# Start-up of the first input projection: x loads, transposes, weight splits and matmul order rearranged

A Trainium2 kernel in Tile, reviewed for correctness before it was run.

## The reference

~~~python
import math
import jax, jax.numpy as jnp
from jax import lax
import numpy as np
D_MODEL = 2048
BATCH = 1
SEQ = 256
DEPTH = 1
MIX_WIDTH = D_MODEL
SSM_WIDTH = MIX_WIDTH // 2
SSM_GROUP = 16
SSM_GROUPS = SSM_WIDTH // SSM_GROUP
SSM_STATE = 64
SGU_WIDTH = MIX_WIDTH - SSM_WIDTH
SGU_HEADS = 8
SGU_HEAD_DIM = SGU_WIDTH // SGU_HEADS
SGU_CHUNK = 128
IN_WIDTH = SSM_WIDTH + 2 * SGU_WIDTH
D_FF = 4 * D_MODEL
EPS = 1e-6
DT_MIN = 1e-3
DT_MAX = 1e-1
kernel_name = "hymba_style_s5_sgu_hybrid_layer"
def rmsnorm(x, g):
    xf = x.astype(jnp.float32)
    xf = xf * lax.rsqrt(jnp.mean(xf * xf, axis=-1, keepdims=True) + EPS)
    return (xf * g.astype(jnp.float32)).astype(x.dtype)
def layernorm(x, g, b):
    xf = x.astype(jnp.float32)
    mu = jnp.mean(xf, axis=-1, keepdims=True)
    var = jnp.mean(jnp.square(xf - mu), axis=-1, keepdims=True)
    y = (xf - mu) * lax.rsqrt(var + EPS) * g.astype(jnp.float32) + b.astype(jnp.float32)
    return y.astype(x.dtype)
def _scan_combine(left, right):
    a_l, b_l = left
    a_r, b_r = right
    return a_l * a_r, a_r * b_l + b_r
def s5_mixer(u, a_re, a_im, b_re, b_im, c_re, c_im, d, log_dt, glu_w, glu_b):
    dtype = u.dtype
    bsz, seq, _ = u.shape
    uf = u.astype(jnp.float32).reshape(bsz, seq, SSM_GROUPS, SSM_GROUP)
    lam = lax.complex(a_re.astype(jnp.float32), a_im.astype(jnp.float32))
    dt = jnp.exp(log_dt.astype(jnp.float32))[:, None]
    a_bar = jnp.exp(lam * dt)
    b_mat = lax.complex(b_re.astype(jnp.float32), b_im.astype(jnp.float32))
    b_bar = ((a_bar - 1.0) / lam)[..., None] * b_mat
    bu = jnp.einsum('bsgh,gph->bsgp', uf.astype(jnp.complex64), b_bar)
    a_seq = jnp.broadcast_to(a_bar, bu.shape)
    _, states = lax.associative_scan(_scan_combine, (a_seq, bu), axis=1)
    c_mat = lax.complex(c_re.astype(jnp.float32), c_im.astype(jnp.float32))
    y = jnp.einsum('bsgp,ghp->bsgh', states, c_mat).real + d.astype(jnp.float32) * uf
    y = jax.nn.gelu(y.reshape(bsz, seq, SSM_WIDTH))
    gate = jax.nn.sigmoid(y @ glu_w.astype(jnp.float32) + glu_b.astype(jnp.float32))
    return (y * gate).astype(dtype)
def sgu_mixer(z, ln_g, ln_b, w_s, b_s):
    bsz, seq, _ = z.shape
    u, v = jnp.split(jax.nn.gelu(z), 2, axis=-1)
    v = layernorm(v, ln_g, ln_b)
    v = v.reshape(bsz, seq // SGU_CHUNK, SGU_CHUNK, SGU_HEADS, SGU_HEAD_DIM)
    causal = jnp.tril(jnp.ones((SGU_CHUNK, SGU_CHUNK), dtype=bool))
    w = jnp.where(causal[None], w_s, jnp.zeros_like(w_s))
    mixed = jnp.einsum('hts,bcshd->bcthd', w, v) + b_s.T[:, :, None]
    return u * mixed.reshape(bsz, seq, SGU_WIDTH)
def setup_inputs(seed: int = 0) -> dict:
    key = jax.random.key(seed)
    ks = jax.random.split(key, 24)
    L = DEPTH
    G, P, H = SSM_GROUPS, SSM_STATE, SSM_GROUP
    f32 = jnp.float32
    nrm = lambda k, shape: jax.random.normal(k, shape, f32)
    x = nrm(ks[0], (BATCH, SEQ, D_MODEL))
    norm_mix_g = 1.0 + 0.02 * nrm(ks[1], (L, D_MODEL))
    w_in = nrm(ks[2], (L, D_MODEL, IN_WIDTH)) * D_MODEL ** -0.5
    n = jnp.arange(P, dtype=f32)
    ssm_a_re = -0.5 + 0.01 * nrm(ks[3], (L, G, P))
    ssm_a_im = math.pi * n + 0.01 * nrm(ks[4], (L, G, P))
    ssm_b_re = nrm(ks[5], (L, G, P, H)) * (2.0 * H) ** -0.5
    ssm_b_im = nrm(ks[6], (L, G, P, H)) * (2.0 * H) ** -0.5
    ssm_c_re = nrm(ks[7], (L, G, H, P)) * (2.0 * P) ** -0.5
    ssm_c_im = nrm(ks[8], (L, G, H, P)) * (2.0 * P) ** -0.5
    ssm_d = nrm(ks[9], (L, G, H))
    ssm_log_dt = jax.random.uniform(ks[10], (L, G), f32, math.log(DT_MIN), math.log(DT_MAX))
    ssm_glu_w = nrm(ks[11], (L, SSM_WIDTH, SSM_WIDTH)) * SSM_WIDTH ** -0.5
    ssm_glu_b = 0.01 * nrm(ks[12], (L, SSM_WIDTH))
    sgu_ln_g = 1.0 + 0.02 * nrm(ks[13], (L, SGU_WIDTH))
    sgu_ln_b = 0.01 * nrm(ks[14], (L, SGU_WIDTH))
    sgu_w = nrm(ks[15], (L, SGU_HEADS, SGU_CHUNK, SGU_CHUNK)) * 0.5 * SGU_CHUNK ** -0.5
    sgu_b = 1.0 + 0.01 * nrm(ks[16], (L, SGU_HEADS, SGU_CHUNK))
    out_norm_ssm_g = 1.0 + 0.02 * nrm(ks[17], (L, SSM_WIDTH))
    out_norm_sgu_g = 1.0 + 0.02 * nrm(ks[18], (L, SGU_WIDTH))
    w_out = nrm(ks[19], (L, MIX_WIDTH, D_MODEL)) * MIX_WIDTH ** -0.5
    norm_mlp_g = 1.0 + 0.02 * nrm(ks[20], (L, D_MODEL))
    w_up = nrm(ks[21], (L, D_MODEL, D_FF)) * D_MODEL ** -0.5
    w_down = nrm(ks[22], (L, D_FF, D_MODEL)) * D_FF ** -0.5
    norm_final_g = 1.0 + 0.02 * nrm(ks[23], (D_MODEL,))
    return {"x": x, "norm_mix_g": norm_mix_g, "w_in": w_in,
            "ssm_a_re": ssm_a_re, "ssm_a_im": ssm_a_im,
            "ssm_b_re": ssm_b_re, "ssm_b_im": ssm_b_im,
            "ssm_c_re": ssm_c_re, "ssm_c_im": ssm_c_im,
            "ssm_d": ssm_d, "ssm_log_dt": ssm_log_dt,
            "ssm_glu_w": ssm_glu_w, "ssm_glu_b": ssm_glu_b,
            "sgu_ln_g": sgu_ln_g, "sgu_ln_b": sgu_ln_b,
            "sgu_w": sgu_w, "sgu_b": sgu_b,
            "out_norm_ssm_g": out_norm_ssm_g, "out_norm_sgu_g": out_norm_sgu_g,
            "w_out": w_out, "norm_mlp_g": norm_mlp_g,
            "w_up": w_up, "w_down": w_down, "norm_final_g": norm_final_g}
def reference(x, norm_mix_g, w_in, ssm_a_re, ssm_a_im, ssm_b_re, ssm_b_im,
              ssm_c_re, ssm_c_im, ssm_d, ssm_log_dt, ssm_glu_w, ssm_glu_b,
              sgu_ln_g, sgu_ln_b, sgu_w, sgu_b, out_norm_ssm_g, out_norm_sgu_g,
              w_out, norm_mlp_g, w_up, w_down, norm_final_g):
    for l in range(DEPTH):
        h = rmsnorm(x, norm_mix_g[l])
        z = h @ w_in[l]
        z_ssm = z[..., :SSM_WIDTH]
        z_sgu = z[..., SSM_WIDTH:]
        y_ssm = s5_mixer(z_ssm, ssm_a_re[l], ssm_a_im[l], ssm_b_re[l], ssm_b_im[l],
                         ssm_c_re[l], ssm_c_im[l], ssm_d[l], ssm_log_dt[l],
                         ssm_glu_w[l], ssm_glu_b[l])
        y_sgu = sgu_mixer(z_sgu, sgu_ln_g[l], sgu_ln_b[l], sgu_w[l], sgu_b[l])
        mixed = jnp.concatenate([rmsnorm(y_ssm, out_norm_ssm_g[l]),
                                 rmsnorm(y_sgu, out_norm_sgu_g[l])], axis=-1)
        x = x + mixed @ w_out[l]
        h = rmsnorm(x, norm_mlp_g[l])
        x = x + jnp.square(jax.nn.relu(h @ w_up[l])) @ w_down[l]
    return rmsnorm(x, norm_final_g)
_first_inputs = setup_inputs
def setup_inputs(seed=0):
    import zlib
    import numpy as np
    out = dict(_first_inputs(seed))
    spreads = {}
    factors = {'norm_mix_g': 3.306,
     'ssm_a_re': 200.0,
     'ssm_glu_b': 26.255,
     'sgu_ln_g': 200.0,
     'sgu_ln_b': 200.0,
     'sgu_b': 200.0,
     'out_norm_ssm_g': 73.544,
     'out_norm_sgu_g': 74.47,
     'norm_mlp_g': 14.008,
     'norm_final_g': 23.884,
     'ssm_a_im': 16.409,
     'ssm_b_re': 29.752,
     'ssm_b_im': 29.144,
     'ssm_c_re': 29.352,
     'ssm_c_im': 29.611,
     'ssm_log_dt': 17.353}
    for name, (base, spread) in spreads.items():
        noise = np.random.default_rng([zlib.crc32(name.encode()), seed]).standard_normal(out[name].shape)
        drawn = base * np.exp(spread * noise) if base else spread * noise
        out[name] = __import__('jax').numpy.asarray(drawn.astype(out[name].dtype))
    for name, factor in factors.items():
        out[name] = (out[name] * factor).astype(out[name].dtype)
    return out
_narrow_inputs = setup_inputs
def setup_inputs(seed=0):
    out = dict(_narrow_inputs(seed))
    wider = {'sgu_ln_g': 11.5,
     'sgu_ln_b': 12.0,
     'sgu_b': 8.83,
     'out_norm_ssm_g': 4.01,
     'out_norm_sgu_g': 4.0,
     'norm_final_g': 3.25}
    for name, times in wider.items():
        mean = out[name].mean()
        out[name] = (mean + times * (out[name] - mean)).astype(out[name].dtype)
    return out
_drawn_inputs = setup_inputs
def setup_inputs(seed=0):
    import zlib
    import numpy as np
    out = dict(_drawn_inputs(seed))
    spreads = {}
    factors = {}
    for name, (base, spread) in spreads.items():
        noise = np.random.default_rng([zlib.crc32(name.encode()), seed]).standard_normal(out[name].shape)
        drawn = base * np.exp(spread * noise) if base else spread * noise
        out[name] = __import__('jax').numpy.asarray(drawn.astype(out[name].dtype))
    for name, factor in factors.items():
        out[name] = (out[name] * factor).astype(out[name].dtype)
    return out
~~~

## The kernel before

This version passed the check below.

Parts that the change does not touch are left out, as marked.

~~~python
import math
from contextlib import ExitStack, nullcontext
import concourse.bass as bass
import concourse.tile as tile
from concourse import mybir
from concourse.masks import make_identity
from concourse._compat import with_exitstack
F32 = mybir.dt.float32
F32R = mybir.dt.float32r
I32 = mybir.dt.int32
BF16 = mybir.dt.bfloat16
AF = mybir.ActivationFunctionType
ALU = mybir.AluOpType
AX = mybir.AxisListType
PSUM = bass.MemoryType.PSUM
P = 128
D = 2048
S = 256
DFF = 8192
W1024 = 1024
NPAIR = 32
ROUNDS = 4
RP = NPAIR // ROUNDS
T4 = 4
NC4 = S // T4
EPS = 1e-6
MAGIC = 12582912.0
TWO_PI = 2.0 * math.pi
Z_PACE, PACE = 1.8, 4
WARMUPS = 8
def _split3(v):
    import struct
    def top(x, bits):
        m, e = math.frexp(x)
        return math.ldexp(math.floor(m * (1 << bits)) / (1 << bits), e)
    def f32(x):
        return struct.unpack("f", struct.pack("f", x))[0]
    a = top(v, 11)
    b = top(v - a, 11)
    return a, b, f32(v - a - b)
@with_exitstack
def hybrid_layer_kernel(
    ctx: ExitStack,
    tc: tile.TileContext,
    x, norm_mix_g, w_in, a_re, a_im, b_re, b_im, c_re, c_im, ssm_d, log_dt, glu_w, glu_b,
    ln_g, ln_b, sgu_w, sgu_b, ong_ssm, ong_sgu, w_out, norm_mlp_g, w_up, w_down, norm_final_g,
    out,
):
    nc = tc.nc
    V, A, T, G = nc.vector, nc.scalar, nc.tensor, nc.gpsimd
# ... lines 51 to 54 left out
    const = ctx.enter_context(tc.tile_pool(name="const", bufs=1))
    apool = ctx.enter_context(tc.tile_pool(name="apool", bufs=1))
    blkp = ctx.enter_context(tc.tile_pool(name="blkp", bufs=4))
    dpool = ctx.enter_context(tc.tile_pool(name="dpool", bufs=1, space=bass.MemoryType.DRAM))
    psa = ctx.enter_context(tc.tile_pool(name="psa", bufs=4, space=PSUM))
    wp1 = ctx.enter_context(tc.tile_pool(name="wp1", bufs=3))
    tmpool = ctx.enter_context(tc.tile_pool(name="tmpool", bufs=2))
    front = ExitStack()
    psx = front.enter_context(tc.tile_pool(name="psx", bufs=1, space=PSUM))
    pss_ = front.enter_context(tc.tile_pool(name="pss", bufs=3, space=PSUM))
    sp = front.enter_context(tc.tile_pool(name="ssmp", bufs=1))
    uid = [0]
    def nm(s):
        uid[0] += 1
        return f"{s}_{uid[0]}"
    def blk(shape, dt=F32, name="blk"):
        return blkp.tile(shape, dt, tag="blk", name=nm(name))
    acc_pools = [psa]
    def acc(shape, name="acc"):
        acc_pools.append(acc_pools.pop(0))
        return acc_pools[-1].tile(shape, F32, tag="acc", name=nm(name))
    def aux(shape, name="aux"):
        return psx.tile(shape, F32, tag="aux", name=nm(name))
    def sx(shape, name="sx"):
        return pss_.tile(shape, F32, tag="sx", name=nm(name))
    def sq2k(shape, tag, bufs, name=None):
        return sp.tile(shape, F32, tag=tag, bufs=bufs, name=nm(name or tag))
    def tmpm(shape, dt=F32, name="tmpm"):
        return tmpool.tile(shape, dt, tag="tmpm", name=nm(name))
    def tmp(shape, name="tmp"):
        return sq2k(shape, "tmp", 4, name)
    def split(hi, lo, src):
        A.activation(hi, src, AF.Copy)
        V.tensor_sub(lo, src, hi.bitcast(F32))
    bg = []
    debt = [-8.0]
    def pump(d):
        debt[0] += d
        while bg and debt[0] > 0:
            try:
                with tc.high_priority(offset=0):
                    c = next(bg[0])
                debt[0] -= c[0] + 0.4 * c[1] + 1 * c[2]
            except StopIteration:
                bg.pop(0)
    def drain_bg():
        while bg:
            pump(1e9)
    fences = []
    def fence(ins):
        fences[:] = [ins.ins] * 4
    def behind():
        return tc.issue_after(fences.pop()) if fences else nullcontext()
    KS = 2
    stream = {"pool": wp1, "fine": True, "kd": 2, "raw": 4, "d": 0.0}
    hooks = []
    def wparts(w, k0, nk, c0, places=None):
        wp, kd = stream["pool"], stream["kd"]
        for q in range(0, nk, kd):
            raw = wp.tile([P, kd, 512], F32, tag="raw", bufs=stream["raw"], name=nm("raw"))
            r0_ = (k0 + q) * P
            fine = stream.pop("fine", False)
            step = 1 if fine else kd
            for s in range(0, kd, step):
                nc.sync.dma_start(
                    raw[:, s : s + step],
                    w[r0_ + s * P : r0_ + (s + step) * P, c0 : c0 + 512].rearrange("(k p) c -> p k c", p=P),
                )
                if fine and s == 0:
                    hooks.pop(0)()
            if hooks:
                hooks.pop(0)()
            for s in range(0, kd, KS):
                if places:
                    hi, lo = places[(q + s) // KS]
                else:
                    hi = wp.tile([P, KS, 512], F32R, tag="whi", bufs=3, name=nm("whi"))
                    lo = wp.tile([P, KS, 512], F32R, tag="wlo", bufs=3, name=nm("wlo"))
                if fine:
                    for kk in range(KS):
                        split(hi[:, kk], lo[:, kk], raw[:, s + kk])
                else:
                    split(hi, lo, raw[:, s : s + KS])
                yield q + s, hi, lo
    def block_A(w, k0, nk, c0, act):
        banks = [acc([P, 2, S], "accA") for _ in range(2)]
        for kp0, hi, lo in wparts(w, k0, nk, c0):
            for m in range(4):
                o = banks[m // 2][:, m % 2]
                ms = slice(m * P, m * P + P)
                for kk in range(KS):
                    kp = kp0 + kk
                    xh, xl = act(kp)
                    first = kp == 0 and m % 2 == 0
                    with behind():
                        T.matmul(o, hi[:, kk, ms], xh, start=first, stop=False, skip_group_check=True)
                    T.matmul(o, hi[:, kk, ms], xl, start=False, stop=False, skip_group_check=True)
                    T.matmul(o, lo[:, kk, ms], xh, start=False, stop=(kp == nk - 1), skip_group_check=True)
                pump(stream["d"] / 4)
        return banks
    def block_A2(w, k0, nk, c0, act):
        banks = [acc([P, 2, S], "accA") for _ in range(4)]
        for kp0, hi, lo in wparts(w, k0, nk, c0):
            for m in range(4):
                o = banks[m]
                ms = slice(m * P, m * P + P)
                for kk in range(KS):
                    kp = kp0 + kk
                    xhl = act(kp)
                    T.matmul(o, hi[:, kk, ms], xhl, start=(kp == 0), stop=False, skip_group_check=True)
                    T.matmul(
                        o[:, 1], lo[:, kk, ms], xhl[:, 0], start=False, stop=(kp == nk - 1),
                        skip_group_check=True,
                    )
        return banks
    def block_B(w, k0, nk, c0, act):
        banks = [acc([P, 512], "accB") for _ in range(2)]
        for kp0, hi, lo in wparts(w, k0, nk, c0):
            for t in range(2):
                ts_ = slice(t * P, t * P + P)
                for kk in range(KS):
                    kp = kp0 + kk
                    xh, xl = act(kp)
                    with behind():
                        T.matmul(banks[t], xh[:, ts_], hi[:, kk], start=(kp == 0), stop=False)
                    T.matmul(banks[t], xh[:, ts_], lo[:, kk], start=False, stop=False)
                    T.matmul(banks[t], xl[:, ts_], hi[:, kk], start=False, stop=(kp == nk - 1))
                    pump(stream["d"] / 4)
        return banks
    xin = [blk([P, D], name="xin") for _ in range(2)]
    gnat = const.tile([16, P], F32, name="gnat")
    vnat = blk([40, P], name="vnat")
    anat = tmp([64, P], "anat")
    ldt_all = tmp([P, 64], "ldt_all")
    dnat = tmp([32, 4, 32], "dnat")
    def load_x(c, n=512):
        cs_ = slice(c, c + n)
        for t in range(2):
            nc.sync.dma_start(xin[t][:, cs_], x[t * P : (t + 1) * P, cs_])
    def load_small():
        nc.sync.dma_start(anat[0:32, :], a_re[0].rearrange("(q g) p -> q (g p)", g=2))
        nc.sync.dma_start(anat[32:64, :], a_im[0].rearrange("(q g) p -> q (g p)", g=2))
        nc.sync.dma_start(ldt_all, log_dt[0].partition_broadcast(P))
    def load_vecs():
        r0 = 0
        for v in (norm_mlp_g, ong_ssm, ong_sgu, glu_b):
            n = v.shape[1] // P
            nc.sync.dma_start(vnat[r0 : r0 + n, :], v[0].rearrange("(k p) -> k p", p=P))
            r0 += n
    nc.sync.dma_start(gnat, norm_mix_g[0].rearrange("(k p) -> k p", p=P))
    load_x(0, 256)
    ident = const.tile([P, P], F32, name="ident")
    make_identity(nc, ident)
    onesm = const.tile([P, P], F32, name="onesm")
    V.memset(onesm, 1.0)
    ones = onesm[:, 0:1]
    halfpi = const.tile([P, 1], F32, name="halfpi")
    V.memset(halfpi, math.pi / 2)
    eps_c = const.tile([P, 1], F32, name="eps_c")
    V.memset(eps_c, EPS)
    warm = const.tile([P, 1], F32, name="warm")
    A.activation(warm, eps_c, AF.Sin)
    vecs = const.tile([P, 56], F32, name="vecs")
    g_mix, g_mlp = vecs[:, 0:16], vecs[:, 16:32]
    g_ssm, g_sgu, gb = vecs[:, 32:40], vecs[:, 40:48], vecs[:, 48:56]
    def rstd_newton(dst, ss, scale, n):
        m = const.tile([P, n], F32, name=nm("rn_m"))
        t1 = const.tile([P, n], F32, name=nm("rn_t"))
        V.tensor_scalar(m, ss, scale, EPS, ALU.mult, ALU.add)
        V.tensor_scalar(dst.bitcast(I32), m.bitcast(I32), 1, None, ALU.logical_shift_right)
        V.tensor_scalar(dst.bitcast(I32), dst.bitcast(I32), -1, 0x5F3759DF, ALU.mult, ALU.add)
        for _ in range(3):
            V.tensor_tensor(t1, dst, dst, ALU.mult)
            V.scalar_tensor_tensor(t1, t1, -0.5, m, ALU.mult, ALU.mult)
            V.scalar_tensor_tensor(dst, t1, 1.5, dst, ALU.add, ALU.mult)
    def rstd_sqrt(dst, ss, scale, n):
        m = const.tile([P, n], F32, name=nm("rq_m"))
        t1 = const.tile([P, n], F32, name=nm("rq_t"))
        A.activation(dst, ss, AF.Sqrt, scale=scale, bias=eps_c)
        V.tensor_scalar(m, ss, scale, EPS, ALU.mult, ALU.add)
        V.reciprocal(dst, dst)
        V.tensor_tensor(t1, dst, dst, ALU.mult)
        V.scalar_tensor_tensor(t1, t1, -0.5, m, ALU.mult, ALU.mult)
        V.scalar_tensor_tensor(dst, t1, 1.5, dst, ALU.add, ALU.mult)
    pwarm = sx([P, P], "pwarm")
    for i in range(WARMUPS):
        T.matmul(pwarm, onesm, onesm, start=True, stop=True)
    def prep_vecs(dst, nat, n):
        pv = aux([P, n], "pv")
        T.transpose(pv, nat, ident[:n, :n])
        V.tensor_copy(dst, pv)
    xT = apool.tile([P, 16, 2, S], F32R, tag="xT", name="xT")
    ssx = const.tile([P, 2, 4], F32, name="ssx")
    rsx = const.tile([P, 2], F32, name="rsx")
    rsB = const.tile([P, S], F32, name="rsB")
    def prep_x(i):
        pt = acc([P, 2, S], "ptx")
        for kk in range(2):
            k = 2 * i + kk
            for t in range(2):
                T.transpose(pt[:, kk, t * P : (t + 1) * P], xin[t][:, k * P : (k + 1) * P], ident)
        for kk in range(2):
            k = 2 * i + kk
            xins[i] = A.activation(xT[:, k, 0], pt[:, kk], AF.Copy, scale=g_mix[:, k : k + 1])
            V.scalar_tensor_tensor(
                xT[:, k, 1], pt[:, kk], g_mix[:, k : k + 1], xT[:, k, 0].bitcast(F32),
                ALU.mult, ALU.subtract,
            )
    xins = {}
    def x_stats(j):
        with tc.issue_after(xins[2 * j + 1].ins):
            for t in range(2):
                junk = tmpm([P, 512], BF16, "junk")
                A.activation(
                    junk, xin[t][:, j * 512 : (j + 1) * 512], AF.Square, accum_out=ssx[:, t, j : j + 1]
                )
    def x_rstd():
        ssx1 = const.tile([P, 2], F32, name="ssx1")
        V.tensor_reduce(ssx1, ssx, AX.X, ALU.add)
        rstd_newton(rsx, ssx1, 1.0 / D, 2)
        prs_ = aux([P, S], "prs")
        for t in range(2):
            dg = tmpm([P, P], F32, "dg")
            V.tensor_scalar(dg, ident, rsx[:, t : t + 1], None, ALU.mult)
            T.matmul(prs_[:, t * P : (t + 1) * P], onesm, dg, start=True, stop=True)
        V.tensor_copy(rsB, prs_)
    def hook(*fs):
        hooks.append(lambda: [f(*a_) for f, *a_ in fs])
    prep_vecs(vecs[:, 0:16], gnat, 16)
    prep_x(0)
    hook((load_x, 256, 256))
    hook((load_x, 512), (prep_x, 1))
    hook((load_x, 1024), (prep_x, 2), (prep_x, 3))
    hook((load_x, 1536), (x_stats, 0))
    hook((load_small,), (prep_x, 4), (prep_x, 5))
    hook((x_stats, 1))
    hook((prep_x, 6), (prep_x, 7), (x_stats, 2))
    hook((x_stats, 3), (x_rstd,))
    hook((load_vecs,))
    for _ in range(3):
        hook()
    hook((prep_vecs, vecs[:, 16:56], vnat, 40))
    def act_xT(k):
        return xT[:, k, 0], xT[:, k, 1]
    Bt = sp.tile([P, 2, NPAIR, 16], F32, name="Bt")
    Ct = sp.tile([P, 2, NPAIR, 16], F32, name="Ct")
    Qb = sp.tile([P, 2, RP, 4, 2, 16], F32, name="Qb")
    Gp = sp.tile([P, RP, 2, 4, 16], F32, name="Gp")
    Tp = sp.tile([P, RP, 2, 4, 16], F32, name="Tp")
    Eg = sp.tile([P, RP, 2, NC4], F32, name="Eg")
    for z in (Qb, Tp, Eg):
        V.memset(z, 0.0)
    id16 = const.tile([32, 16], F32, name="id16")
    V.tensor_tensor(id16, ident[0:32, 0:16], ident[0:32, 16:32], ALU.add)
    gmask = const.tile([32, 2], F32, name="gmask")
    V.tensor_reduce(
        gmask, ident[0:32, 0:32].rearrange("p (g h) -> p g h", g=2), AX.X, ALU.add
    )
    cidx_i = sp.tile([P, NC4], I32, name="cidx_i")
    G.iota(cidx_i, pattern=[[1, NC4]], base=0, channel_multiplier=0)
    cidx = sp.tile([P, NC4], F32, name="cidx")
    G.tensor_copy(cidx, cidx_i)
    def t32(name):
        return sp.tile([P, 32], F32, name=nm(name))
    def s32(tag):
        return sp.tile([P, 32], F32, tag=tag, bufs=2, name=nm(tag))
    lam = sp.tile([P, 2, 32], F32, name="lam")
    lre, lim = lam[:, 0], lam[:, 1]
    dcol, frq, rho4 = t32("dcol"), t32("frq"), t32("rho4")
    chr_ = sp.tile([P, 4, 2, 32], F32, name="chr_")
    chi_ = sp.tile([P, 4, 2, 32], F32, name="chi_")
    def exact_exp(dst, src):
        xc, k, r, k1 = s32("xc"), s32("k"), s32("r"), s32("k1")
        V.tensor_scalar(xc, src, -104.0, 89.5, ALU.max, ALU.min)
        V.tensor_scalar(k, xc, 1.0 / math.log(2.0), MAGIC, ALU.mult, ALU.add)
        V.tensor_scalar(k, k, -MAGIC, None, ALU.add)
        V.scalar_tensor_tensor(r, k, -0.693359375, xc, ALU.mult, ALU.add)
        V.scalar_tensor_tensor(r, k, 2.12194440e-4, r, ALU.mult, ALU.add)
        V.tensor_scalar(dst, r, 1.0 / math.factorial(7), None, ALU.mult)
        for n in range(6, 0, -1):
            V.scalar_tensor_tensor(dst, dst, 1.0 / math.factorial(n), r, ALU.add, ALU.mult)
        V.tensor_scalar(dst, dst, 1.0, None, ALU.add)
        V.tensor_scalar(k1, k, 0.5, MAGIC, ALU.mult, ALU.add)
        V.tensor_scalar(k1, k1, -MAGIC, None, ALU.add)
        V.tensor_sub(k, k, k1)
        for kk in (k1, k):
            ki = sp.tile([P, 32], I32, tag="ki", bufs=2, name=nm("ki"))
            V.tensor_scalar(ki, kk, 127.0, None, ALU.add)
            V.tensor_scalar(ki, ki, 23, None, ALU.logical_shift_left)
            V.tensor_tensor(dst, dst, ki.bitcast(F32), ALU.mult)
    def reduce_mod(dst, src, m):
        c1, c2, c3 = _split3(m)
        n = s32("n")
        V.tensor_scalar(n, src, 1.0 / m, MAGIC, ALU.mult, ALU.add)
        V.tensor_scalar(n, n, -MAGIC, None, ALU.add)
        V.scalar_tensor_tensor(dst, n, -c1, src, ALU.mult, ALU.add)
        V.scalar_tensor_tensor(dst, n, -c2, dst, ALU.mult, ALU.add)
        V.scalar_tensor_tensor(dst, n, -c3, dst, ALU.mult, ALU.add)
    def gen_scalars():
        pa = sx([P, 64], "pa")
        T.transpose(pa, anat, ident[:64, :64])
        V.tensor_copy(lam.rearrange("p a q -> p (a q)"), pa)
        ldt = s32("ldt")
# ... lines 358 to 373 left out
        reduce_mod(r4, th, math.pi / 2)
        V.tensor_scalar(frq, r4, 2.0 / math.pi, None, ALU.mult)
        V.tensor_tensor(rho4, er, er, ALU.mult)
        V.tensor_tensor(rho4, rho4, rho4, ALU.mult)
# ... lines 378 to 381 left out
        nr, den, tq = t32("nr"), t32("den"), t32("tq")
        V.tensor_scalar(nr, ar, -1.0, None, ALU.add)
        V.tensor_tensor(den, lre, lre, ALU.mult)
        V.tensor_tensor(tq, lim, lim, ALU.mult)
# ... lines 386 to 399 left out
        ta = sp.tile([P, 2, 32], F32, name="ta")
# ... lines 401 to 408 left out
    def gen_ct():
        bcn = sp.tile([P, D], F32, tag="W1", bufs=1, name="bcn")
        for i, src in enumerate((b_re, b_im, c_re, c_im)):
            rows_ = bcn[i * 32 : (i + 1) * 32]
            if i < 2:
                nc.sync.dma_start(rows_, src[0].rearrange("(q g) p h -> q (g p h)", g=2))
            else:
                for g in range(2):
                    nc.sync.dma_start(
                        rows_.rearrange("q (c g p) -> q g c p", c=16, g=2)[:, g],
                        src[0].rearrange("(q g) c p -> q g c p", g=2)[:, g],
                    )
        for e in range(4):
            nc.sync.dma_start(dnat[:, e, :], ssm_d[0].rearrange("(q g) c -> q (g c)", g=2))
        yield 0.0, 0.0, 0.0
        bn = bcn[0:64].rearrange("r (gp h) -> r h gp", h=16)
        cn = bcn[64:128].rearrange("r (c gp) -> r c gp", c=16)
        for which in range(2):
            rs_ = slice(which * 64, (which + 1) * 64)
            for h2 in range(2):
                pc = sx([P, 8, 2, 32], "pc")
                for h8 in range(8):
                    T.transpose(
                        pc[:, h8].rearrange("p i q -> p (i q)"),
                        (bn if which == 0 else cn)[:, h2 * 8 + h8], ident[rs_, rs_],
                    )
                dst = (Bt if which == 0 else Ct)[:, :, :, h2 * 8 : (h2 + 1) * 8]
                if which == 0:
                    A.activation(
                        dst.rearrange("p i q h -> p (i q) h"), pc.rearrange("p h i q -> p (i q) h"), AF.Copy
                    )
                    yield 0.0, 0.7, 0.6
                else:
                    for i in range(2):
                        A.activation(
                            dst[:, i], pc[:, :, i].rearrange("p h q -> p q h"), AF.Copy,
                            scale=(1.0 if i == 0 else -1.0),
                        )
# ... lines 447 to 464 left out
    qcs, gcs = {}, {}
    def bc_s(ch, which, r):
        prs = slice(r * RP, (r + 1) * RP)
        return ch[:, :, which, prs].rearrange("p n q -> p q n").unsqueeze(3).to_broadcast(sh4)
# ... lines 469 to 480 left out
    def gen_w1(r):
        W1 = sp.tile([P, 2, RP, P], F32, tag="W1", bufs=1, name=nm("W1"))
# ... lines 483 to 494 left out
    def gen_tab(r):
        prs = slice(r * RP, (r + 1) * RP)
        cosT, sinT, rhoT = (sp.tile(sh, F32, tag=n_, bufs=(1 if n_ == "rhoT" else 2), name=nm(n_)) for n_ in ("cosT", "sinT", "rhoT"))
        tabs[r] = (cosT, sinT, rhoT)
# ... lines 499 to 510 left out
        A.activation(cosT, cosT, AF.Sin, scale=-6.2831850, bias=halfpi)
        A.activation(rhoT, rho4[:, prs].unsqueeze(2).to_broadcast(sh), AF.Copy)
        G.memset(rhoT[:, :, 0:1], 0.0)
        yield 0.0, 1.0, 0.0
    def gen_gprod(r):
        gcs[r] = [sq2k([P, RP, 5, 16], "gc", 2) for _ in range(2)]
        for i in range(2):
            A.activation(gcs[r][i][:, :, 0, :], Ct[:, i, r * RP : (r + 1) * RP], AF.Copy)
        yield 0.0, 0.4, 0.0
        yield from cmul([gcs[r][i][:, :, 1:5, :] for i in range(2)], bc_s(chr_, 1, r), bc_s(chi_, 1, r),
                        bc_m(Ct, 0, r), bc_m(Ct, 1, r), sh4, ALU.add, ALU.subtract)
    def gen_gcopy(r):
        for i in range(2):
            for g in range(2):
                A.activation(
                    Gp[i * 64 : (i + 1) * 64, :, g], gcs[r][i][g * 64 : (g + 1) * 64, :, 1:5, :], AF.Copy
                )
                yield 0.0, 0.5, 0.0
    def gen_k(r):
        prs = slice(r * RP, (r + 1) * RP)
        pk = sx([32, RP, 4, 16], "pk")
        for q in range(RP):
            for i in range(2):
                last = T.matmul(
                    pk[:, q].rearrange("p d c -> p (d c)"), Qb[:, i, q, 0].rearrange("p g h -> p (g h)"),
                    gcs[r][i][:, q, 0:4].rearrange("p d c -> p (d c)"),
                    start=(i == 0), stop=(i == 1),
                )
        fence(last)
        yield 0.0, 0.0, 1.6
        k4 = sq2k([32, RP, 4, 16], "k4", 1)
        dI = tmp([32, RP, 16], "dI")
        A.activation(k4, pk, AF.Copy)
        V.tensor_tensor(
            dI, id16.unsqueeze(1).to_broadcast([32, RP, 16]),
# ... lines 546 to 549 left out
        for e in range(4):
            for g in range(2):
                A.activation(
                    Tp[e * 32 : (e + 1) * 32, :, g, 3 - e : 4, :], k4[:, :, 0 : e + 1, :], AF.Copy,
                    scale=gmask[:, g : g + 1],
                )
                yield 0.0, 0.3, 0.0
    zd = dpool.tile([W1024, 4, NC4], F32, name="zd")
    yd = dpool.tile([W1024, 4, NC4], F32, name="yd")
    u2, yTs = {}, {}
    def z_out(r, bank):
# ... lines 561 to 565 left out
        rows_ = zd[r * 256 : (r + 1) * 256]
        nc.sync.dma_start(rows_.rearrange("(m p) j c -> p m j c", p=P), zst)
        u2[r] = sq2k([P, RP, NC4], "uy", 5, "u2")
        for e in range(4):
            nc.sync.dma_start(
                u2[r][e * 32 : (e + 1) * 32], rows_[:, 3 - e, :].rearrange("(q p) c -> p q c", p=32)
            )
    e63 = slice(0, NC4 - 1)
    pfs = {}
    def gen_f(r):
        pfs[r] = [sx(sh, "pf") for _ in range(2)]
        for q in range(RP):
            for i in range(2):
                T.matmul(pfs[r][i][:, q], w1s[r][:, i, q], u2[r][:, q], start=True, stop=True)
            yield 0.0, 0.0, 0.45
    def gen_rot(r):
# ... lines 582 to 590 left out
        for i in range(2):
# ... lines 592 to 596 left out
            for g in range(2):
                gs_ = slice(g * 64, (g + 1) * 64)
                V.tensor_tensor(
                    Eg[i * 64 : (i + 1) * 64, :, g, 1:], t1[gs_], t2[gs_],
                    ALU.subtract if i == 0 else ALU.add,
                )
                yield 0.6, 0.0, 0.0
    def gen_y(r):
        py = sx(sh, "py")
        for q in range(RP):
            T.matmul(
                py[:, q], Tp[:, q].rearrange("p g j c -> p (g j c)"), u2[r][:, q],
                start=(q == 0), stop=False, skip_group_check=True,
            )
            if q % 2 == 1:
                yield 0.0, 0.0, 0.45
        for g in range(2):
            for q in range(RP):
                last = T.matmul(
                    py[g * 64 : (g + 1) * 64, q], Gp[:, q, g].rearrange("p j c -> p (j c)"), Eg[:, q, g],
                    start=False, stop=True, skip_group_check=True,
                )
        fence(last)
        yield 0.0, 0.0, 1.6
        yst = sq2k(sh, "zst", 2, "yst")
        A.activation(yst, py, AF.Gelu_apprx_tanh)
        rows_ = yd[r * 256 : (r + 1) * 256]
        for g in range(2):
            for j in range(4):
                p0 = g * 64 + j * 16
                nc.sync.dma_start(
                    rows_[:, j, :].rearrange("(q g p) c -> g p q c", g=2, p=16)[g], yst[p0 : p0 + 16]
                )
        yTs[r] = sq2k([P, 2, 4, NC4], "uy", 5, "yT")
        nc.sync.dma_start(yTs[r], rows_.rearrange("(m p) j c -> p m j c", p=P))
        yield 0.0, 0.5, 0.0
    def zip_gens(*gens):
        gens = list(gens)
        while gens:
            for g_ in list(gens):
                try:
                    yield next(g_)
                except StopIteration:
                    gens.remove(g_)
    bg += [gen_scalars(), gen_ct(), gen_qprod(0), gen_qcopy(0), gen_w1(0), gen_tab(0), gen_gprod(0),
           gen_gcopy(0), gen_k(0), gen_qprod(1), gen_qcopy(1), gen_tab(1), gen_gprod(1)]
    stream["d"] = Z_PACE
    for n in range(2):
        banks = block_A(w_in, 0, 16, n * 512, act_xT)
        for i, bank in enumerate(banks):
            z_out(n * 2 + i, bank)
    def gen_lane(r):
        if r > 0:
            yield from gen_gcopy(r)
            yield from gen_k(r)
            if r < 3:
                yield from gen_qcopy(r + 1)
                yield from gen_gprod(r + 1)
                yield from gen_tab(r + 1)
        if r < 3:
            yield from gen_w1(r + 1)
        if r < 2:
            yield from gen_qprod(r + 2)
    def gen_rest():
        for r in range(4):
            yield from gen_f(r)
            yield from zip_gens(gen_rot(r), gen_lane(r))
            yield from gen_y(r)
    bg.append(gen_rest())
    stream["d"] = PACE
    lngw = blk([P, 2, W1024], name="lngw")
    nc.sync.dma_start(lngw[:, 0], ln_g[0].partition_broadcast(P))
    wbuf = blk([P, 2, 8, P], name="wbuf")
    wraw = wbuf[:, 0]
    nc.sync.dma_start(wraw, sgu_w.rearrange("h t s -> t h s"))
    G.affine_select(
        out=wraw, in_=wraw, pattern=[[0, 8], [-1, P]], compare_op=ALU.is_ge, fill=0.0,
# ... lines 674 to 679 left out
    bhi, blo = wbuf[0:8, 1, 3:6].bitcast(F32R), brow.bitcast(F32R)
    nc.sync.dma_start(brow[:, 0], ln_b.rearrange("o (h t) -> (o h) t", h=8))
    nc.sync.dma_start(brow[:, 2], sgu_b)
    vn = blk([P, 2, W1024], name="vn")
    for n in range(2):
        banks = block_B(w_in, 0, 16, 2048 + n * 512, act_xT)
        for t in range(2):
            A.activation(
                vn[:, t, n * 512 : (n + 1) * 512], banks[t], AF.Gelu_apprx_tanh, scale=rsx[:, t : t + 1]
            )
        if n == 0:
            for h2 in range(2):
                pw = aux([P, 4, P], "pwt")
                for h in range(4):
                    T.transpose(pw[:, h], wraw[:, h2 * 4 + h], ident)
                A.activation(wT[:, h2 * 4 : (h2 + 1) * 4], pw, AF.Copy)
            rw = const.tile([P, 8], F32, name="rw")
            rw8 = const.tile([P, 8, 8], F32, name="rw8")
            V.tensor_reduce(rw8, wraw.rearrange("p h (a b) -> p h a b", b=16), AX.X, ALU.add)
            V.tensor_reduce(rw, rw8, AX.X, ALU.add)
            pr = aux([8, P], "pr")
            T.transpose(pr, rw, ident)
            A.activation(brow[:, 1], pr, AF.Copy)
            split(bhi, blo, brow)
            halves = ((bhi, bhi, blo, None, None), (bhi, blo, bhi, bhi, blo))
            for side in range(2):
                for i, half in enumerate(halves[side]):
                    if half is not None:
                        which = 0 if side == 0 else (1 if i < 3 else 2)
                        nc.gpsimd.dma_start(
                            rows[i : i + 1, side].rearrange("o (h t) -> o h t", h=8), half[:, which]
                        )
    def gen_ln():
        for t in range(2):
            st = const.tile([P, 2, 6], F32, name=nm("bnst"))
            for n in range(2):
                V.bn_stats(st[:, n], vn[:, t, n * 512 : (n + 1) * 512])
            mv = const.tile([P, 2], F32, name=nm("bnmv"))
            V.bn_aggr(mv, st)
            rv = const.tile([P, 1], F32, name=nm("bnrs"))
# ... lines 720 to 727 left out
    for n in range(2):
        banks = block_A(w_in, 0, 16, 1024 + n * 512, act_xT)
        for i in range(2):
            m0 = n * 4 + i * 2
            um = uT[:, m0 : m0 + 2]
            V.tensor_tensor(um, banks[i], rsB.unsqueeze(1).to_broadcast([P, 2, S]), ALU.mult)
            A.activation(um, um, AF.Gelu_apprx_tanh)
    hl = apool.tile([P, 2, 8, 2, S], F32R, tag="xT", name="hl")
    yhl, bhl = hl[:, 0], hl[:, 1]
    def rms_stats(sq_of, dst, nm_):
        tot = tmpool.tile([P, 2, S], F32, tag="sqt", bufs=1, name=nm("sqt"))
# ... lines 739 to 745 left out
        for t in range(2):
            T.matmul(pss[:, t : t + 1], tot[:, 0, t * P : (t + 1) * P], ones, start=True, stop=True)
        V.tensor_copy(dst, pss)
    for h2 in range(4):
        pm = acc([P, 2, S], "pm")
        for hh in range(2):
            h = h2 * 2 + hh
            hs = slice(h * P, (h + 1) * P)
            T.matmul(
                pm[:, hh].rearrange("p (c t) -> p c t", c=2), rows[:, 0, hs],
                rows[:, 1, hs].unsqueeze(1).to_broadcast([5, 2, P]),
                start=True, stop=False, skip_group_check=True,
            )
            for c in range(2):
                T.matmul(
                    pm[:, hh, c * P : (c + 1) * P], vn[:, c, hs], wT[:, h],
                    start=False, stop=True, skip_group_check=True,
                )
        V.tensor_tensor(uT[:, h2 * 2 : h2 * 2 + 2], pm, uT[:, h2 * 2 : h2 * 2 + 2], ALU.mult)
        for hh in range(2):
            h = h2 * 2 + hh
            A.activation(bhl[:, h, 0], uT[:, h], AF.Copy, scale=g_sgu[:, h : h + 1])
            V.scalar_tensor_tensor(
                bhl[:, h, 1], uT[:, h], g_sgu[:, h : h + 1], bhl[:, h, 0].bitcast(F32),
                ALU.mult, ALU.subtract,
            )
    ssb = const.tile([P, 2], F32, name="ssb")
    rsb = const.tile([P, 2], F32, name="rsb")
    rms_stats(lambda h2, sq: A.activation(sq, uT[:, h2 * 2 : h2 * 2 + 2], AF.Square), ssb, "b")
    rstd_newton(rsb, ssb, 1.0 / W1024, 2)
    x2 = []
    for t in range(2):
        xt = blk([P, D], name="x2")
        nc.sync.dma_start(xt, x[t * P : (t + 1) * P, :])
        x2.append(xt)
    def wout_half(kt0, act, rs):
        for n in range(4):
            banks = block_B(w_out, kt0, 8, n * 512, act)
            for t in range(2):
                sl = x2[t][:, n * 512 : (n + 1) * 512]
                V.scalar_tensor_tensor(sl, banks[t], rs[:, t : t + 1], sl, ALU.mult, ALU.add)
            yield n
    for _ in wout_half(8, lambda k: (bhl[:, k, 0], bhl[:, k, 1]), rsb):
        pass
    drain_bg()
    stream["d"] = 0.0
    for r in range(4):
        A.activation(yhl[:, 2 * r : 2 * r + 2, 0], yTs[r].rearrange("p m j c -> p m (j c)"), AF.Copy)
        V.tensor_sub(
            yhl[:, 2 * r : 2 * r + 2, 1], yTs[r].rearrange("p m j c -> p m (j c)"),
# ... lines 796 to 821 left out
    ssa = const.tile([P, 2], F32, name="ssa")
    rsa = const.tile([P, 2], F32, name="rsa")
# ... lines 824 to 829 left out
    ss2 = const.tile([P, 2, 4], F32, name="ss2")
    x2T = apool.tile([P, 16, 2, S], F32R, tag="xT", name="x2T")
# ... lines 832 to 848 left out
    ss2s = const.tile([P, 2], F32, name="ss2s")
    V.tensor_reduce(ss2s, ss2, AX.X, ALU.add)
    rs2 = const.tile([P, 2], F32, name="rs2")
    rstd_newton(rs2, ss2s, 1.0 / D, 2)
    rs2q = const.tile([P, 2], F32, name="rs2q")
    V.tensor_tensor(rs2q, rs2, rs2, ALU.mult)
    front.close()
    psm = ctx.enter_context(tc.tile_pool(name="psm", bufs=4, space=PSUM))
    acc_pools[:] = [psa] * 4 + [psm] * 4
    mp = ctx.enter_context(tc.tile_pool(name="mlp", bufs=1))
    gfin = mp.tile([P, D], F32, name="gfin")
    nc.sync.dma_start(gfin, norm_final_g.partition_broadcast(P))
    dacc = mp.tile([P, 2, D], F32, name="dacc")
    ss3 = const.tile([P, 2, 8], F32, name="ss3")
    V.memset(ss3, 0.0)
    def last_add(t, c, cw, bank):
        d_ = dacc[:, t, c : c + cw]
        V.scalar_tensor_tensor(d_, bank, rs2q[:, t : t + 1], d_, ALU.mult, ALU.add)
        junk = mp.tile([P, 512], F32, tag="rl", bufs=2, name=nm("junk3"))
# ... lines 868 to 871 left out
    NF = 4
    for f in range(NF):
        hT = []
        for cb in range(4):
            banks = block_A2(w_up, 0, 16, f * 2048 + cb * 512, lambda k: x2T[:, k])
            ht = mp.tile([P, 4, 2, S], F32R, tag="hT", bufs=6, name=nm("hT"))
            for i in range(2):
                rl = mp.tile([P, 2, S], F32, tag="rl", bufs=2, name=nm("rl"))
                sq = mp.tile([P, 2, S], F32, tag="sqm", bufs=2, name=nm("sqm"))
                cr = mp.tile([P, 2, S], F32, tag="cr", bufs=2, name=nm("cr"))
# ... lines 882 to 911 left out
    big = apool.tile([P, 4, 2, KS, 512], F32R, tag="xT", name="wlast")
# ... lines 913 to 916 left out
    for t in range(2):
# ... lines 918 to 930 left out
        s3 = const.tile([P, 1], F32, name=nm("s3"))
        r3 = const.tile([P, 1], F32, name=nm("r3"))
# ... lines 933 to 943 left out
_INS = ["x", "norm_mix_g", "w_in", "ssm_a_re", "ssm_a_im", "ssm_b_re", "ssm_b_im", "ssm_c_re",
# ... lines 945 to 947 left out
_OUTS = [((1, 256, 2048), "float32")]
def kernel(**inputs):
# ... lines 950 to 956 left out
    for name in _INS:
        a = _np.ascontiguousarray(inputs[name])
        arrays[f"in_{name}_dram"] = a
        args.append(nc.dram_tensor(f"in_{name}_dram", a.shape, _mybir.dt.from_np(a.dtype), kind="ExternalInput").ap())
    for i, (shape, dtype) in enumerate(_OUTS):
        dt = _mybir.dt.from_np(_np.dtype(dtype))
        args.append(nc.dram_tensor(f"out_{i}_dram", shape, dt, kind="ExternalOutput").ap())
# ... lines 964 to 969 left out
~~~

## The change

The change shortens the time until the first projection matmuls run and keeps TensorE busy while x arrives. x now loads in 256-column pieces, with the first pieces split over the sync and scalar queues. Each pair of transposes is issued in the middle of the preceding weight trip through a `mids` list, and the first trip runs all four output blocks per k-tile. The squared-sum statistics of x move behind the last transpose evacuation, and `issue_after` edges keep early ACT, DVE and PE work in the intended order.

~~~diff
--- before.py
+++ after.py
@@ -83,10 +83,11 @@
         return tmpool.tile(shape, dt, tag="tmpm", name=nm(name))
     def tmp(shape, name="tmp"):
         return sq2k(shape, "tmp", 4, name)
     def split(hi, lo, src):
-        A.activation(hi, src, AF.Copy)
+        h_ = A.activation(hi, src, AF.Copy)
         V.tensor_sub(lo, src, hi.bitcast(F32))
+        return h_
     bg = []
     debt = [-8.0]
     def pump(d):
         debt[0] += d
@@ -107,10 +108,12 @@
         return tc.issue_after(fences.pop()) if fences else nullcontext()
     KS = 2
     stream = {"pool": wp1, "fine": True, "kd": 2, "raw": 4, "d": 0.0}
     hooks = []
+    mids = []
     def wparts(w, k0, nk, c0, places=None):
         wp, kd = stream["pool"], stream["kd"]
+        first_hi = None
         for q in range(0, nk, kd):
             raw = wp.tile([P, kd, 512], F32, tag="raw", bufs=stream["raw"], name=nm("raw"))
             r0_ = (k0 + q) * P
             fine = stream.pop("fine", False)
@@ -131,26 +134,40 @@
                     hi = wp.tile([P, KS, 512], F32R, tag="whi", bufs=3, name=nm("whi"))
                     lo = wp.tile([P, KS, 512], F32R, tag="wlo", bufs=3, name=nm("wlo"))
                 if fine:
                     for kk in range(KS):
-                        split(hi[:, kk], lo[:, kk], raw[:, s + kk])
+                        with tc.issue_after((gmix_in if kk == 0 else xins[0]).ins):
+                            first_hi = split(hi[:, kk], lo[:, kk], raw[:, s + kk])
                 else:
-                    split(hi, lo, raw[:, s : s + KS])
+                    with tc.issue_after(first_hi.ins) if first_hi and mids else nullcontext():
+                        split(hi, lo, raw[:, s : s + KS])
                 yield q + s, hi, lo
     def block_A(w, k0, nk, c0, act):
         banks = [acc([P, 2, S], "accA") for _ in range(2)]
+        def product(m, kk, which, kp, hi, lo):
+            wt = (hi, hi, lo)[which][:, kk, m * P : m * P + P]
+            return T.matmul(
+                banks[m // 2][:, m % 2], wt, act(kp)[which == 1],
+                start=(kp == 0 and m % 2 == 0 and which == 0), stop=(kp == nk - 1 and which == 2),
+                skip_group_check=True,
+            )
         for kp0, hi, lo in wparts(w, k0, nk, c0):
+            if kp0 == 0 and len(mids) == 7:
+                for kk in range(KS):
+                    for which in (0, 2, 1):
+                        for m in range(4):
+                            last = product(m, kk, which, kk, hi, lo)
+                    if kk == 0:
+                        mids.pop(0)(last)
+                pump(stream["d"])
+                continue
             for m in range(4):
-                o = banks[m // 2][:, m % 2]
-                ms = slice(m * P, m * P + P)
                 for kk in range(KS):
-                    kp = kp0 + kk
-                    xh, xl = act(kp)
-                    first = kp == 0 and m % 2 == 0
-                    with behind():
-                        T.matmul(o, hi[:, kk, ms], xh, start=first, stop=False, skip_group_check=True)
-                    T.matmul(o, hi[:, kk, ms], xl, start=False, stop=False, skip_group_check=True)
-                    T.matmul(o, lo[:, kk, ms], xh, start=False, stop=(kp == nk - 1), skip_group_check=True)
+                    for which in range(3):
+                        with behind() if which == 0 else nullcontext():
+                            last = product(m, kk, which, kp0 + kk, hi, lo)
+                if m == 1 and mids:
+                    mids.pop(0)(last)
                 pump(stream["d"] / 4)
         return banks
     def block_A2(w, k0, nk, c0, act):
         banks = [acc([P, 2, S], "accA") for _ in range(4)]
@@ -186,12 +203,12 @@
     vnat = blk([40, P], name="vnat")
     anat = tmp([64, P], "anat")
     ldt_all = tmp([P, 64], "ldt_all")
     dnat = tmp([32, 4, 32], "dnat")
-    def load_x(c, n=512):
-        cs_ = slice(c, c + n)
+    def load_x(c, engines=(nc.sync, nc.sync)):
+        cs_ = slice(c, c + 256)
         for t in range(2):
-            nc.sync.dma_start(xin[t][:, cs_], x[t * P : (t + 1) * P, cs_])
+            engines[t].dma_start(xin[t][:, cs_], x[t * P : (t + 1) * P, cs_])
     def load_small():
         nc.sync.dma_start(anat[0:32, :], a_re[0].rearrange("(q g) p -> q (g p)", g=2))
         nc.sync.dma_start(anat[32:64, :], a_im[0].rearrange("(q g) p -> q (g p)", g=2))
         nc.sync.dma_start(ldt_all, log_dt[0].partition_broadcast(P))
@@ -200,10 +217,10 @@
         for v in (norm_mlp_g, ong_ssm, ong_sgu, glu_b):
             n = v.shape[1] // P
             nc.sync.dma_start(vnat[r0 : r0 + n, :], v[0].rearrange("(k p) -> k p", p=P))
             r0 += n
-    nc.sync.dma_start(gnat, norm_mix_g[0].rearrange("(k p) -> k p", p=P))
-    load_x(0, 256)
+    load_x(0, (nc.sync, nc.scalar))
+    nc.scalar.dma_start(gnat, norm_mix_g[0].rearrange("(k p) -> k p", p=P))
     ident = const.tile([P, P], F32, name="ident")
     make_identity(nc, ident)
     onesm = const.tile([P, P], F32, name="onesm")
     V.memset(onesm, 1.0)
@@ -236,24 +253,30 @@
         V.tensor_tensor(t1, dst, dst, ALU.mult)
         V.scalar_tensor_tensor(t1, t1, -0.5, m, ALU.mult, ALU.mult)
         V.scalar_tensor_tensor(dst, t1, 1.5, dst, ALU.add, ALU.mult)
     pwarm = sx([P, P], "pwarm")
-    for i in range(WARMUPS):
-        T.matmul(pwarm, onesm, onesm, start=True, stop=True)
+    def keep_warm(n):
+        for _ in range(n):
+            T.matmul(pwarm, onesm, onesm, start=True, stop=True)
+    keep_warm(WARMUPS)
     def prep_vecs(dst, nat, n):
         pv = aux([P, n], "pv")
         T.transpose(pv, nat, ident[:n, :n])
-        V.tensor_copy(dst, pv)
+        return V.tensor_copy(dst, pv)
     xT = apool.tile([P, 16, 2, S], F32R, tag="xT", name="xT")
     ssx = const.tile([P, 2, 4], F32, name="ssx")
     rsx = const.tile([P, 2], F32, name="rsx")
     rsB = const.tile([P, S], F32, name="rsB")
-    def prep_x(i):
+    def prep_x(i, after=None):
         pt = acc([P, 2, S], "ptx")
-        for kk in range(2):
-            k = 2 * i + kk
-            for t in range(2):
-                T.transpose(pt[:, kk, t * P : (t + 1) * P], xin[t][:, k * P : (k + 1) * P], ident)
+        for t in range(2):
+            with tc.issue_after(after.ins) if after else nullcontext():
+                for kk in range(2):
+                    k = 2 * i + kk
+                    tr = T.transpose(pt[:, kk, t * P : (t + 1) * P], xin[t][:, k * P : (k + 1) * P], ident)
+            if i == 0:
+                with tc.issue_after(tr.ins):
+                    keep_warm(2)
         for kk in range(2):
             k = 2 * i + kk
             xins[i] = A.activation(xT[:, k, 0], pt[:, kk], AF.Copy, scale=g_mix[:, k : k + 1])
             V.scalar_tensor_tensor(
@@ -261,9 +284,9 @@
                 ALU.mult, ALU.subtract,
             )
     xins = {}
     def x_stats(j):
-        with tc.issue_after(xins[2 * j + 1].ins):
+        with tc.issue_after(xins[7].ins):
             for t in range(2):
                 junk = tmpm([P, 512], BF16, "junk")
                 A.activation(
                     junk, xin[t][:, j * 512 : (j + 1) * 512], AF.Square, accum_out=ssx[:, t, j : j + 1]
@@ -279,18 +302,16 @@
             T.matmul(prs_[:, t * P : (t + 1) * P], onesm, dg, start=True, stop=True)
         V.tensor_copy(rsB, prs_)
     def hook(*fs):
         hooks.append(lambda: [f(*a_) for f, *a_ in fs])
-    prep_vecs(vecs[:, 0:16], gnat, 16)
+    gmix_in = prep_vecs(vecs[:, 0:16], gnat, 16)
     prep_x(0)
-    hook((load_x, 256, 256))
-    hook((load_x, 512), (prep_x, 1))
-    hook((load_x, 1024), (prep_x, 2), (prep_x, 3))
-    hook((load_x, 1536), (x_stats, 0))
-    hook((load_small,), (prep_x, 4), (prep_x, 5))
-    hook((x_stats, 1))
-    hook((prep_x, 6), (prep_x, 7), (x_stats, 2))
-    hook((x_stats, 3), (x_rstd,))
+    hook()
+    for i in range(1, 8):
+        hook((load_x, i * 256), *([(load_small,)] if i == 4 else []))
+        mids.append(lambda last, i=i: prep_x(i, last))
+    hook()
+    hook()
     hook((load_vecs,))
     for _ in range(3):
         hook()
     hook((prep_vecs, vecs[:, 16:56], vnat, 40))
@@ -642,8 +663,12 @@
            gen_gcopy(0), gen_k(0), gen_qprod(1), gen_qcopy(1), gen_tab(1), gen_gprod(1)]
     stream["d"] = Z_PACE
     for n in range(2):
         banks = block_A(w_in, 0, 16, n * 512, act_xT)
+        if n == 0:
+            for j in range(4):
+                x_stats(j)
+            x_rstd()
         for i, bank in enumerate(banks):
             z_out(n * 2 + i, bank)
     def gen_lane(r):
         if r > 0:
~~~

## The check

The check is the build for the chip, then a run in the instruction-level simulator with its race detector on. The run must end, and the outputs must be finite and agree with the reference within bounds. The ways it can end:

A. it passes
B. a data race: two accesses to the same memory (SBUF, PSUM or DRAM) that nothing orders, a PSUM bank conflict among them
C. a semaphore race: a wait that different increments can meet, or an increment or clear that is not ordered with a wait and can change what the wait sees
D. deadlock or hang: instructions wait on each other for ever, whether the build finds the cycle, the simulator stops, or the run times out
E. NaN or inf turns up in an output or on the way
F. wrong values: finite, but they differ from the reference by more than the check allows
G. a read of memory that was never written or still holds another tile's data, or an access out of bounds
H. the build refuses the kernel: no space, an operand or instruction that the hardware rules do not allow, or a check of the builder such as low-precision accumulation
I. the chip stops the program with an error

## The review, before the run

**Load and transpose coverage (highest risk).** There are 15 hooks. The fine first trip pops two, the empty one and `load_x(256)`. Trip q then pops `load_x((q+1)*256)`, so trips 0 to 6 load pieces 1 to 7. `mids` holds seven closures with `i=i` bound, popped in trips 0 to 6. `prep_x(i, last)` is therefore traced in trip i-1, after that trip's hook has loaded columns 256i to 256i+255, exactly what its transposes read. Trip i reads `xT[:, 2i]` and `xT[:, 2i+1]`, written one trip earlier. Safe.

**PSUM accumulation.** `product` sets `start` only for `kp == 0 and m % 2 == 0 and which == 0`. In the special trip, kk=0/which=0 runs m=0 (start, bank 0), m=1 (bits clear, overwrite), m=2 (start, bank 1), m=3. No later start touches either bank. Tile orders same-bank writes within a tile, and the old code relied on the same order. The three terms `(hi, hi, lo)[which]` and `act(kp)[which == 1]` match the old hi·xh, hi·xl, lo·xh. Later `block_A` calls find `mids` empty and take the ordinary loop with the old order and flags.

**PSUM slots.** `psa` has four slots. First writes come as pt0, banks[0], banks[1], pt1, and then pt2 to pt7 rotate through the two pt slots. Every reader of each pt is traced inside its own `prep_x`. The next block's two banks take slots freed by pt6 and pt7. No tile waits on a reader that is traced after it.

**pwarm.** Four more matmuls go to `pwarm` in `prep_x(0)`, before any other `sx` tile is written. It is never read and its operands are initialised. Its bank differs from `pt`. Safe.

**Order edges.** Every `issue_after` target is traced earlier than the block it governs, among them `gmix_in` on DVE, `xins[0]`, `xins[7]` and `first_hi` on ACT, `last` and `tr` on PE. The added edges all point backwards, so they cannot form a cycle alone. `first_hi` is None in later `wparts` calls, and the guard falls back to `nullcontext()`. `gmix_in` and `xins` are closure names filled before `block_A` first runs.

**Queue and slot cycles.** A raw DMA of trip t≥4 waits for the split of trip t-4. That split may wait on a `whi` slot from trip t-7. For t≤7 this reaches only trip 0, whose x pieces were issued at the beginning. Sync-queue order cannot close a loop.

**Statistics.** `x_stats` needs `xins[7]`, which exists after block 0, and all of xin is traced as loaded by then. `x_rstd` is traced before the first `z_out`, so `rsB` is written before it is needed. The first background generators shown do not need `rsB`.

**Background pacing.** The special trip pumps 1.8 once instead of 0.45 four times. Debt passes zero in trip 4 at m=1 as before (-8 + 1.8·4 + 0.9 = 0.1). `load_small` is issued in trip 3, so `anat` is loaded before `gen_scalars` is traced.

**Later vectors.** `load_vecs` moves to trip 1 of block 1 and its `prep_vecs` to trip 5, hooks 10 and 14. Both come before `lngw`, so the `blk` order stays xin, xin, vnat, lngw. Their visible uses are later.

**DMA engines.** The two scalar-queue loads are plain HWDGE copies. Tile inserts their waits. No dtype cast or transpose is involved.

**Numerics.** Only the accumulation order of one trip changes, in fp32.

**Least trusted place.** `tr = T.transpose(...)` followed by `tr.ins`, and `gmix_in.ins` from `V.tensor_copy`, rely on return values unused in the visible old code. `T.matmul` and `A.activation` were already used that way, so a build error is unlikely.

Chances: A 0.91, B 0.015, C 0.005, D 0.025, E 0.005, F 0.01, G 0.01, H 0.015, I 0.005.

Forecast: A.

## The result

The version passed the check.

## An earlier try

An earlier version of this change read memory that it had not written, or went out of bounds:

~~~text
RuntimeError: Attempt to read data for sbuf tensor ldt_all_5_89 (id: 11) accessed memory that's uninitialized
~~~

From that version to this one:

~~~diff
--- before.py
+++ after.py
@@ -78,20 +78,21 @@
     def sx(shape, name="sx"):
         return pss_.tile(shape, F32, tag="sx", name=nm(name))
     def sq2k(shape, tag, bufs, name=None):
         return sp.tile(shape, F32, tag=tag, bufs=bufs, name=nm(name or tag))
     def tmpm(shape, dt=F32, name="tmpm"):
         return tmpool.tile(shape, dt, tag="tmpm", name=nm(name))
     def tmp(shape, name="tmp"):
         return sq2k(shape, "tmp", 4, name)
     def split(hi, lo, src):
-        A.activation(hi, src, AF.Copy)
+        h_ = A.activation(hi, src, AF.Copy)
         V.tensor_sub(lo, src, hi.bitcast(F32))
+        return h_
     bg = []
     debt = [-8.0]
     def pump(d):
         debt[0] += d
         while bg and debt[0] > 0:
             try:
                 with tc.high_priority(offset=0):
                     c = next(bg[0])
                 debt[0] -= c[0] + 0.4 * c[1] + 1 * c[2]
@@ -105,18 +106,19 @@
         fences[:] = [ins.ins] * 4
     def behind():
         return tc.issue_after(fences.pop()) if fences else nullcontext()
     KS = 2
     stream = {"pool": wp1, "fine": True, "kd": 2, "raw": 4, "d": 0.0}
     hooks = []
     mids = []
     def wparts(w, k0, nk, c0, places=None):
         wp, kd = stream["pool"], stream["kd"]
+        first_hi = None
         for q in range(0, nk, kd):
             raw = wp.tile([P, kd, 512], F32, tag="raw", bufs=stream["raw"], name=nm("raw"))
             r0_ = (k0 + q) * P
             fine = stream.pop("fine", False)
             step = 1 if fine else kd
             for s in range(0, kd, step):
                 nc.sync.dma_start(
                     raw[:, s : s + step],
                     w[r0_ + s * P : r0_ + (s + step) * P, c0 : c0 + 512].rearrange("(k p) c -> p k c", p=P),
@@ -128,21 +130,22 @@
             for s in range(0, kd, KS):
                 if places:
                     hi, lo = places[(q + s) // KS]
                 else:
                     hi = wp.tile([P, KS, 512], F32R, tag="whi", bufs=3, name=nm("whi"))
                     lo = wp.tile([P, KS, 512], F32R, tag="wlo", bufs=3, name=nm("wlo"))
                 if fine:
                     for kk in range(KS):
                         with tc.issue_after((gmix_in if kk == 0 else xins[0]).ins):
-                            split(hi[:, kk], lo[:, kk], raw[:, s + kk])
+                            first_hi = split(hi[:, kk], lo[:, kk], raw[:, s + kk])
                 else:
-                    split(hi, lo, raw[:, s : s + KS])
+                    with tc.issue_after(first_hi.ins) if first_hi and mids else nullcontext():
+                        split(hi, lo, raw[:, s : s + KS])
                 yield q + s, hi, lo
     def block_A(w, k0, nk, c0, act):
         banks = [acc([P, 2, S], "accA") for _ in range(2)]
         def product(m, kk, which, kp, hi, lo):
             wt = (hi, hi, lo)[which][:, kk, m * P : m * P + P]
             return T.matmul(
                 banks[m // 2][:, m % 2], wt, act(kp)[which == 1],
                 start=(kp == 0 and m % 2 == 0 and which == 0), stop=(kp == nk - 1 and which == 2),
                 skip_group_check=True,
@@ -276,19 +279,19 @@
         for kk in range(2):
             k = 2 * i + kk
             xins[i] = A.activation(xT[:, k, 0], pt[:, kk], AF.Copy, scale=g_mix[:, k : k + 1])
             V.scalar_tensor_tensor(
                 xT[:, k, 1], pt[:, kk], g_mix[:, k : k + 1], xT[:, k, 0].bitcast(F32),
                 ALU.mult, ALU.subtract,
             )
     xins = {}
     def x_stats(j):
-        with tc.issue_after(xins[2 * j + 1].ins):
+        with tc.issue_after(xins[7].ins):
             for t in range(2):
                 junk = tmpm([P, 512], BF16, "junk")
                 A.activation(
                     junk, xin[t][:, j * 512 : (j + 1) * 512], AF.Square, accum_out=ssx[:, t, j : j + 1]
                 )
     def x_rstd():
         ssx1 = const.tile([P, 2], F32, name="ssx1")
         V.tensor_reduce(ssx1, ssx, AX.X, ALU.add)
         rstd_newton(rsx, ssx1, 1.0 / D, 2)
@@ -298,21 +301,21 @@
             V.tensor_scalar(dg, ident, rsx[:, t : t + 1], None, ALU.mult)
             T.matmul(prs_[:, t * P : (t + 1) * P], onesm, dg, start=True, stop=True)
         V.tensor_copy(rsB, prs_)
     def hook(*fs):
         hooks.append(lambda: [f(*a_) for f, *a_ in fs])
     gmix_in = prep_vecs(vecs[:, 0:16], gnat, 16)
     prep_x(0)
     hook()
     for i in range(1, 8):
-        hook((load_x, i * 256))
+        hook((load_x, i * 256), *([(load_small,)] if i == 4 else []))
         mids.append(lambda last, i=i: prep_x(i, last))
-    hook((load_small,))
+    hook()
     hook()
     hook((load_vecs,))
     for _ in range(3):
         hook()
     hook((prep_vecs, vecs[:, 16:56], vnat, 40))
     def act_xT(k):
         return xT[:, k, 0], xT[:, k, 1]
     Bt = sp.tile([P, 2, NPAIR, 16], F32, name="Bt")
     Ct = sp.tile([P, 2, NPAIR, 16], F32, name="Ct")
~~~

## Which parts matter

Each of these was run through the same check:

- the change without its part at lines 190 to 205 (from `def load_x(c, n=512):`) of the kernel before: was refused by the build ("IndexError: slice (Some(1792), Some(2304), None) for dimension 1 is out of range [0, 2048] for [128, 2048] /   line 153, in block_A: for kp0, hi, lo in wparts(w, k0, nk, c0): /   line 129, in wparts: hooks.pop(0)()")

## Why

**Background work against its loads.** The earlier try decides this place. It stopped with an uninitialised read of `ldt_all`, and in the printed lines only `load_small` writes that tile, in `nc.sync.dma_start(ldt_all, log_dt[0].partition_broadcast(P))`.

`pump` traces background generators once `debt` rises above zero. With `debt = [-8.0]` and `Z_PACE` 1.8, four trips leave -0.8. In trip 4 the steps of 0.45 give -0.35 at m=0 and +0.10 at m=1. `gen_scalars` is first in `bg`, so it is first traced there. Its printed lines read `anat`; the line that reads `ldt_all` lies among those left out.

Counting hooks from 0, trip 0 pops hooks 0 and 1, and trip q pops hook q+1. In the earlier try `hook((load_small,))` came after the seven loads, as hook 8, so it was traced in trip 7, three trips after `gen_scalars`. The passing version attaches it to `i == 4`, hook 4, traced in trip 3. The version before the change also had it as hook 4. A read traced before its only write has nothing to wait for.

**x pieces.** `load_x(i * 256)` is hook i, traced in trip i-1 before that trip's split. `prep_x(i, last)` comes later in the same trip, from `mids.pop(0)(last)`. The products of trip i then read `xT[:, 2i]` and `xT[:, 2i+1]`. One more empty hook in front would move each load to trip i, behind the transposes that read it (not run).

The width and the calls must change together. With the old `n=512` kept, the call for i=7 asks for columns 1792 to 2304 of 2048, and the build refused it.

**PSUM flags.** The special first trip has four blocks open in two banks. `start=(kp == 0 and m % 2 == 0 and which == 0)` clears the bits of bank 0 at m=0 and of bank 1 at m=2, once each. Blocks m=1 and m=3 find clear bits and overwrite. The Trainium skill's page "PSUM — Partial Sum Buffer" says a starting matmul clears the bits of the whole bank on the quadrants it writes. A start on m=1 as well would make the next product into m=0 replace its first one (not run).

**PSUM slots.** `psa` has four. `pt` of `prep_x(0)`, the two banks and `pt` of `prep_x(1)` fill them. Each later `pt` takes a slot whose readers, the `A.activation` and the `V.scalar_tensor_tensor`, are traced in an earlier `prep_x`. The banks stay open throughout, and two slots are left to rotate.

**Order edges.** Each `issue_after` points at an instruction traced earlier, among them `gmix_in`, `xins[0]`, `first_hi`, `last`, `tr`. They add no edge towards later code. `x_stats` now uses `xins[7]`, which exists because the calls moved behind block 0. Left in an early hook, that lookup would have found no key (not run).

**Statistics.** `x_rstd()` stands before the `z_out` loop of n=0, so `rsB` is written before any later reader. The lines of `z_out` that would use it are left out.

**What is not settled.** The step from the earlier try also added the `first_hi` edges and changed the `x_stats` edge, so `load_small` was not tested alone. The name `ldt_all` points to it. Why the simulator named `ldt_all` before `anat` cannot be seen from the printed lines. No run shows whether the `issue_after` edges are needed for correct results.

## On a chip

The pass does not show whether the start-up is faster on a chip. The Trainium skill's page "DMA: Bandwidth & Descriptors" says DMAs issued from the sync and scalar queues run on the same 16 engines, so sharing the first loads between them saves only issue time. Whether the extra `keep_warm` matmuls hold the TensorE clock up is not shown by any run here.

## The review in hindsight

The review was right, and its deciding step was the pacing count: "Debt passes zero in trip 4 at m=1 as before (-8 + 1.8·4 + 0.9 = 0.1). `load_small` is issued in trip 3". That is the place where the earlier try broke, with the load in trip 7 instead. The hook count behind it, trip q popping hook q+1, also closed the x pieces.

There is a real flaw in the ranking. The review called the `.ins` return values the least trusted place, and put pacing eighth. The hook list had been rebuilt with new empty entries while `bg` kept its own trigger, so the order of `load_small` against `pump` held by one trip only. The paragraph also named only `anat`; `ldt_all` is written by the same function, and it was the tile that the tool reported.

## What to carry to other kernels

When a change reorders a list of deferred calls, count again the trip in which each call is traced, and compare it with every consumer that a different counter starts. Here loads were moved by hooks while their reader was started by a budget, and a load traced three trips after its reader produced a read of unwritten memory. When a helper's default width changes, check every call together with it, since the old width with the new offsets ran past the tile.
